# A change to a kernel

A Trainium2 kernel in raw Bass. Each change is traced through the code before it is run; then its result is given, and at the end why.

## The inputs

From the reference program:

~~~python
D_MODEL = 1024
BATCH = 1
SEQ = 256
DEPTH = 2
HEAD_DIM = 64
BRANCH_DIM = 512
CONV_CH = BRANCH_DIM
CONV_K = 3
ATT_HEADS = BRANCH_DIM // HEAD_DIM
ATT_DIM = ATT_HEADS * HEAD_DIM
RWKV_HEADS = BRANCH_DIM // HEAD_DIM
RWKV_DIM = RWKV_HEADS * HEAD_DIM
DECAY_LORA = 64
AAA_LORA = 64
GATE_LORA = 128
N_BRANCH = 3
MIX_DIM = CONV_CH + ATT_DIM + RWKV_DIM
MOBA_BLOCK = 256
MOBA_TOPK = 3
MOBA_Q_CHUNK = 32
ROPE_THETA = 10000.0
D_FF = 2816
N_EXPERTS = 8
EXPERT_TOPK = 2
MOE_ROWS = 256
LN_EPS = 1e-5
GN_EPS = 64e-5
DN_ALPHA = (2 * DEPTH) ** 0.25
DN_BETA = (8 * DEPTH) ** -0.25
N_DENSE = (DEPTH + 1) // 2
N_MOE = DEPTH // 2
IN_SPLITS = [CONV_CH] * 3 + [ATT_DIM] * 3 + [RWKV_DIM] * 3 + [DECAY_LORA, AAA_LORA, GATE_LORA] + [D_MODEL] * N_BRANCH
P_TOTAL = sum(IN_SPLITS)
SHIFT_DIM = 3 * RWKV_DIM + DECAY_LORA + AAA_LORA + GATE_LORA
kernel_name = "hybrid_conv_moba_rwkv7_deepnorm_moe"
_drawn_inputs = setup_inputs
def setup_inputs(seed: int = 0) -> dict:
    key = jax.random.key(seed)
    ks = jax.random.split(key, 32)
    n = lambda i, shape, s: jax.random.normal(ks[i], shape, jnp.float32) * s
    L = DEPTH
    return {
        "x": n(0, (BATCH, SEQ, D_MODEL), 1.0),
        "w_in": n(1, (L, D_MODEL, P_TOTAL), D_MODEL ** -0.5),
        "conv_w": n(2, (L, CONV_K, CONV_CH), CONV_K ** -0.5),
        "shift_mu": jax.random.uniform(ks[3], (L, SHIFT_DIM), jnp.float32),
        "decay_w0": jax.random.uniform(ks[4], (L, RWKV_DIM), jnp.float32, -4.0, 0.5),
        "decay_w2": n(5, (L, DECAY_LORA, RWKV_DIM), 0.1 * DECAY_LORA ** -0.5),
        "aaa_a0": n(6, (L, RWKV_DIM), 0.1),
        "aaa_w2": n(7, (L, AAA_LORA, RWKV_DIM), AAA_LORA ** -0.5),
        "gate_w2": n(8, (L, GATE_LORA, RWKV_DIM), GATE_LORA ** -0.5),
        "k_k": 1.0 + n(9, (L, RWKV_DIM), 0.1),
        "k_a": 1.0 + n(10, (L, RWKV_DIM), 0.1),
        "r_k": n(11, (L, RWKV_HEADS, HEAD_DIM), 0.1),
        "gn_g": 1.0 + n(12, (L, RWKV_DIM), 0.1),
        "gn_b": n(13, (L, RWKV_DIM), 0.02),
        "w_branch": n(14, (L, MIX_DIM, D_MODEL), BRANCH_DIM ** -0.5),
        "w_out": n(15, (L, D_MODEL, D_MODEL), D_MODEL ** -0.5 * DN_BETA),
        "ln1_g": 1.0 + n(16, (L, D_MODEL), 0.1),
        "ln1_b": n(17, (L, D_MODEL), 0.02),
        "ln2_g": 1.0 + n(18, (L, D_MODEL), 0.1),
        "ln2_b": n(19, (L, D_MODEL), 0.02),
        "ffn_w_gate": n(20, (N_DENSE, D_MODEL, D_FF), D_MODEL ** -0.5),
        "ffn_w_up": n(21, (N_DENSE, D_MODEL, D_FF), D_MODEL ** -0.5),
        "ffn_w_down": n(22, (N_DENSE, D_FF, D_MODEL), D_FF ** -0.5 * DN_BETA),
        "router_w": n(23, (N_MOE, D_MODEL, N_EXPERTS), D_MODEL ** -0.5),
        "moe_w_gate": n(24, (N_MOE, N_EXPERTS, D_MODEL, D_FF), D_MODEL ** -0.5),
        "moe_w_up": n(25, (N_MOE, N_EXPERTS, D_MODEL, D_FF), D_MODEL ** -0.5),
        "moe_w_down": n(26, (N_MOE, N_EXPERTS, D_FF, D_MODEL), D_FF ** -0.5 * DN_BETA),
    }
def setup_inputs(seed=0):
    import zlib
    import numpy as np
    out = dict(_drawn_inputs(seed))
    spreads = {}
    factors = {'decay_w2': 8.0, 'aaa_a0': 5.771, 'k_k': 8.0, 'k_a': 2.775, 'gn_g': 3.312, 'gn_b': 8.0}
    for name, (base, spread) in spreads.items():
        noise = np.random.default_rng([zlib.crc32(name.encode()), seed]).standard_normal(out[name].shape)
        drawn = base * np.exp(spread * noise) if base else spread * noise
        out[name] = __import__('jax').numpy.asarray(drawn.astype(out[name].dtype))
    for name, factor in factors.items():
        out[name] = (out[name] * factor).astype(out[name].dtype)
    return out
~~~

## The kernel

This version passes the check below. Parts that the changes do not touch are left out, as marked.

~~~python
import math
from contextlib import ExitStack
import numpy as np
import concourse.bass as bass
from concourse import mybir
F32 = mybir.dt.float32
F32R = mybir.dt.float32r
I32 = mybir.dt.int32
U32 = mybir.dt.uint32
ALU = mybir.AluOpType
ACT = mybir.ActivationFunctionType
AX = mybir.AxisListType
P = 128
T = 256
D = 1024
KD = D // P
NT = T // P
L = 2
HD = 64
BR = 512
BT = BR // P
DFF = 2816
NPAIR = DFF // (2 * P)
NE = 8
# ... lines 25 to 27 left out
UN = 2048
UD = 32
LEVELS = 7
C_ID, C_BLK, C_ROT, C_SI, C_LEV = 0, P, 2 * P, 3 * P, 5 * P
# ... lines 32 to 35 left out
R_TOP, R_EXP, R_IDX, R_GATE, R_ONE, R_TWO, R_MASK, R_POS, R_SUM, R_END = 0, 8, 10, 12, 16, 24, 32, 40, 48, 56
# ... lines 37 to 42 left out
SEGMENTS = (("lora", 4608, 1, 1), ("rkv", 3072, 6, 6), ("conv", 0, 6, 6), ("gate0", 4864, 4, 4), ("qkv", 1536, 6, 6),
            ("branch0", 0, 2, 4), ("gate1", 5888, 4, 4), ("branch1", 1, 2, 4),
            ("gate2", 6912, 4, 4), ("branch2", 2, 2, 4), ("out", 0, 4, 0))
RKV = (0, 2, 4, 1, 3, 5)
UNIT0 = {s[0]: sum(x[2] for x in SEGMENTS[:i]) for i, s in enumerate(SEGMENTS)}
JOB0 = {s[0]: sum(x[3] for x in SEGMENTS[:i]) for i, s in enumerate(SEGMENTS)}
MIX_UNITS = sum(s[2] for s in SEGMENTS)
MIX_JOBS = sum(s[3] for s in SEGMENTS)
FFN_UNITS = 3 * NPAIR
MOE_U0 = 2 * MIX_UNITS + FFN_UNITS
# ... lines 53 to 67 left out
    earlier = [y for y in range(x) if place_of(y) == place_of(x)]
# ... lines 69 to 73 left out
TIMELINE = (
    ("units", "lora", 0, 1), ("units", "rkv", 0, 1),
    ("shift", 6), ("lora_in",),
    ("units", "rkv", 1, 2), ("shift", 0), ("lora_w", 0), ("rate_w", 0),
    ("units", "rkv", 2, 3), ("shift", 1), ("ksq", 0), ("lora_a", 0), ("rate_a", 0), ("decay", 0), ("exps", 0),
    ("units", "rkv", 3, 4), ("ss", 0), ("knorm", 0), ("shift", 2),
    ("units", "rkv", 4, 5), ("spread", 0), ("kk", 0), ("spill",),
# ... lines 81 to 92 stand in the diff
    ("front", "qkv", 1), ("cu", 0, 1), ("back", "qkv", 1), ("cy", 0, 1), ("yrow", 0), ("decayed", 1),
    ("front", "qkv", 2), ("mean", 0), ("back", "qkv", 2), ("var", 0), ("tok", 1),
    ("front", "qkv", 3), ("scaled", 0), ("bonus", 1), ("back", "qkv", 3), ("rope", 0), ("scores", 1, 0),
# ... lines 96 to 111 stand in the diff
def trunk(nc, x, x_t, w_in, w_branch, w_out, w2, gate_w2, par, const, const_att, const_moe, ln_gb,
          router, ffn_gate, ffn_up, ffn_down, moe_gate, moe_up, moe_down, out):
    ctx = ExitStack()
    with ctx:
        place = {"at": -(-nc.sbuf_base // 64) * 64}
# ... lines 117 to 122 left out
        raw = [sb(f"raw{i}", [P, UN]) for i in range(3)]
        w_hi = [sb(f"w_hi{i}", [P, UN], F32R) for i in range(3)]
        w_lo = [sb(f"w_lo{i}", [P, UN], F32R) for i in range(3)]
        x_hi = sb("x_hi", [P, KD, T], F32R)
        x_lo = sb("x_lo", [P, KD, T], F32R)
        o_hi = sb("o_hi", [P, BT, T], F32R)
        o_lo = sb("o_lo", [P, BT, T], F32R)
# ... lines 130 to 134 left out
        small = sb("small", [P, 128])
        w2_s = sb("w2_s", [P, 2, BR])
        gw2_s = sb("gw2_s", [P, BR])
        dsh = sb("dsh", [P, 2, T])
        cat = sb("cat", [P, 3 * P])
        inv = sb("inv", [P, NT, 2, 2])
        arena = place["at"]
        rkvl = sb("rkvl", [P, 14, T])
        share = sb("share", [P, 12, T])
# ... lines 144 to 162 left out
        xf = sb("xf", [P, KD, T])
# ... lines 164 to 167 left out
        sel = sb("sel", [P, NT, 2, P], F32R)
        selt = sb("selt", [P, T], F32R)
        cmo = sb("cmo", [P, E_END])
        rt_s = sb("rt_s", [P, KD, NE])
        route = sb("route", [P, NT, R_END])
        idx = sb("idx", [P, NT, 8], U32)
        flag = sb("flag", [P, 2], I32)
        posm = sb("posm", [P, NT, NE])
        gsel = sb("gsel", [P, NT, NE])
# ... lines 177 to 184 left out
        W = [nc.alloc_psum_tensor(f"W{i}", [P, 512], F32) for i in range(3)]
        Y = [nc.alloc_psum_tensor(f"Y{i}", [P, 512], F32) for i in range(4)]
        E = nc.alloc_psum_tensor("E", [P, 512], F32)
# ... lines 188 to 191 left out
        strict = cst[:, C_SI:C_SI + P]
# ... lines 193 to 203 left out
        S = {}
        def sem(name):
            if name not in S:
                S[name] = ctx.enter_context(nc.semaphore(name))
            return S[name]
        raw_full = [sem(f"raw_full{i}") for i in range(3)]
# ... lines 210 to 215 left out
        hi_done, lo_done = sem("hi_done"), sem("lo_done")
# ... lines 217 to 222 left out
            def link(ins):
                n[0] += 1
                ins.then_inc(s, 1)
                eng.wait_ge(s, n[0])
# ... lines 227 to 229 left out
        def _(sp):
            def load(u, i, first, second):
                if u >= 3:
# ... lines 233 to 235 left out
                    sp.wait_ge(hi_done, split)
                    sp.wait_ge(lo_done, split)
                sp.dma_start(*first).then_inc(raw_full[u % 3], 16)
                sp.dma_start(*second).then_inc(raw_full[u % 3], 16)
            def load_cols(u, i, w, col):
                d = raw[u % 3][:].rearrange("p (k c) -> p k c", k=KD)
                s = w[:, bass.ds(col, 256)].rearrange("(k p) c -> p k c", p=P)
                load(u, i, (d[:, 0:4, :], s[:, 0:4, :]), (d[:, 4:8, :], s[:, 4:8, :]))
# ... lines 244 to 252 left out
            def pair_loads(u, i, wg, wu, wd, row_in, row_hid):
                with sp.Fori(1, NPAIR) as j:
                    load_gate_up(u + 2, i + j - 1, wg, wu, row_in, 256 * j)
# ... lines 256 to 264 stand in the diff
                    if kind == "out":
                        for q in range(n):
                            load_rows(u + q, 0, w_out[l], 256 * q)
                    elif kind.startswith("branch"):
                        for q in range(n):
                            load_rows(u + q, 0, w_branch[l, :, q * 512:(q + 1) * 512], where * BR, BT)
                    elif n % 3 == 0 and kind != "rkv":
                        with sp.Fori(0, n // 3) as i:
                            for s in range(3):
# ... lines 274 to 282 stand in the diff
                    load_gate_up(u, 0, ffn_gate, ffn_up, 0, 0)
                    load_gate_up(u + 1, 0, ffn_gate, ffn_up, 0, P)
                    pair_loads(u, 0, ffn_gate, ffn_up, ffn_down, 0, 0)
            def expert_loads(u, cold):
                def load_tile(x, e, c, src, k):
                    pl = place_of(x)
                    back, y = tile_before(x)
                    if isinstance(e, int) and e < back and not cold:
                        if pl[1]:
                            sp.wait_ge(sem("gated"), 8 * L)
                        else:
                            sp.wait_ge(lo_done, u - (u - 1 - pl[0]) % 3)
                    else:
                        done = u + FFN_UNITS * (e - back) + y + 1 + 6 * c
                        sp.wait_ge(lo_done, done if isinstance(done, int) else sp.to_reg(done))
# ... lines 298 to 326 left out
            sp.wait_ge(sem("flag_ready"), 1)
            with sp.If(sp.value_load(flag[0:1, 0:1], min_val=0, max_val=1)):
                expert_loads(END_U, True)
            sp.wait_ge(sem("out_ready"), 1)
            sp.dma_start(out[0:P, :], xtok[:, 0, :]).then_inc(sem("out_stored"), 16)
            for h in range(2):
                c = slice(h * 512, (h + 1) * 512)
                sp.wait_ge(sem("out_ready"), h + 2)
                sp.dma_start(out[P:2 * P, c], xtok[:, 1, c]).then_inc(sem("out_stored"), 16)
            sp.wait_ge(sem("out_stored"), 16 * 3)
        @block.tensor
        def _(pe):
# ... lines 339 to 342 left out
            def unit_ready(u, i=0):
                pe.wait_ge(lo_done, u + 1 + 3 * i)
# ... lines 345 to 348 left out
            def x_part(fresh, k, t=NT - 1):
                if fresh == 0:
                    if k % 2 == 0:
                        pe.wait_ge(sem("x_lo_ready"), k // 2 + 1)
                elif k % 4 == 0:
# ... lines 354 to 366 stand in the diff
                                   k == 0, k == KD - 1)
                if 1 in parts:
                    last.then_inc(w_used, 1)
            def branch_unit(l, b, u, j, parts=(0, 1)):
                if 0 in parts:
                    unit_ready(u)
                    pe.wait_ge(sem("o_hi_ready"), 3 * l + b + 1)
                    pe.wait_ge(sem("o_lo_ready"), 3 * l + b + 1)
# ... lines 375 to 383 left out
            def front(l, kind, q, part=0):
# ... lines 385 to 389 left out
            def back(l, kind, q):
                front(l, kind, q, 1)
            def out_part(l, q, u, t):
# ... lines 393 to 396 left out
                for k in range(2):
                    kk = 2 * q + k
# ... lines 399 to 416 left out
            def units(l, kind, a, b):
# ... lines 418 to 438 left out
                    pe.wait_ge(sem("w2_full"), 16 * (l + 1))
# ... lines 440 to 481 left out
            def scores(l, p, c):
# ... lines 483 to 487 left out
                    pe.wait_ge(sem("pass_done"), n)
# ... lines 489 to 498 left out
            def invert(l, p):
                if p:
                    pe.wait_ge(sem("o_lo_ready"), 3 * l + 2)
                untranspose(2 * l + p, 0)
# ... lines 503 to 508 left out
            def level(l, p, v):
# ... lines 510 to 570 left out
                pe.wait_ge(sem("gw2_full"), 16 * (l + 1))
# ... lines 572 to 706 left out
            def select_rows(half, banks):
                for k in range(4):
                    out_ap = tiles(banks[k // 2][:])[:, k % 2, :]
                    kk = slice((4 * half + k) * P, (4 * half + k + 1) * P)
# ... lines 711 to 832 left out
            def last_combine():
                pe.wait_ge(sem("selt_ready"), NE)
# ... lines 835 to 856 left out
            for t in range(NT):
                if t:
                    norm_transposes(2, t)
                pe.wait_ge(sem("xf_ready"), 2 * t + 2)
# ... lines 861 to 874 stand in the diff
                experts(END_U, NE)
                pe.wait_ge(sem("selt_ready"), 2 * NE)
            last_combine()
        @block.scalar
        def _(act):
# ... lines 880 to 886 stand in the diff
            def split_expert(u, x, e, n, c=0):
                act.wait_ge(landed[place_of(x)], full_at(x, n) + 16 * c)
                act.wait_ge(w_used, u + FFN_UNITS * e + x - 2 + 6 * c)
                A(w_hi[(u + x) % 3][:], landing(place_of(x))[:], ACT.Copy).then_inc(hi_done, 1)
# ... lines 891 to 896 left out
            def free_place(l, kind, q):
                if kind == "qkv" and q == 0:
                    act.wait_ge(sem("o_hi_ready"), 3 * l + 1)
                    act.wait_ge(sem("o_lo_ready"), 3 * l + 1)
                if kind in ("gate1", "gate2") and q == 0:
                    wait_jobs(act, l * MIX_JOBS + JOB0[f"branch{int(kind[-1]) - 1}"] + 4)
            def units(l, kind, a, b):
# ... lines 904 to 908 left out
            def front(l, kind, q):
                if kind != "lora" or l == 0:
                    split_hi(layer_unit(l) + UNIT0[kind] + q + 2)
            def back(l, kind, q):
# ... lines 913 to 916 left out
            def spill_stream(l):
                if l:
                    act.wait_ge(sem("xn_ready"), 4)
# ... lines 920 to 925 stand in the diff
                n = 2 * l + p
                act.wait_ge(sem("lora_done"), 2 * n + 1)
# ... lines 928 to 969 left out
            def cg(l, p, c):
# ... lines 971 to 973 left out
            def cu(l, p, c):
# ... lines 975 to 977 left out
            def yrow(l, p):
# ... lines 979 to 981 left out
            def mean(l, p):
# ... lines 983 to 985 left out
            def var(l, p):
# ... lines 987 to 990 left out
            def bonus(l, p):
# ... lines 992 to 1001 left out
            def copy_x(n, v):
                at = 2 * (LEVELS - 1) * n + 2 * v
                for c in range(NT):
                    act.wait_ge(sem("x_done"), at + c + 1)
                    A(xm[:, 4 * c:4 * c + 4, :], tiles(Y[c][:], 4), ACT.Copy).then_inc(sem("x_ready"), 1)
            def invert(l, p):
                copy_x(2 * l + p, 0)
            def level(l, p, v):
                n = 2 * l + p
                at = 2 * (LEVELS - 1) * n + 2 * (v - 1)
                for c in range(NT):
                    act.wait_ge(sem("mx_done"), at + c + 1)
                    A(mt[:, 4 * c:4 * c + 4, :], tiles(Y[c][:], 4), ACT.Copy).then_inc(sem("mx_ready"), 1)
# ... lines 1015 to 1022 left out
            def softmax(l, half):
# ... lines 1024 to 1030 left out
            def probs_t(l, part):
                for h in range(4 * part, 4 * part + 4):
                    act.wait_ge(sem("pt_done"), 8 * l + h + 1)
                    A(pr[:, h, :, :].rearrange("p s q -> p (s q)"), Y[h % 3][:, 0:3 * P], ACT.Copy).then_inc(sem("pt_ready"), 1)
            def att_out(l, part):
                if part == 0:
                    act.wait_ge(w_used, layer_unit(l) + UNIT0["branch0"] + 2)
# ... lines 1038 to 1053 stand in the diff
                    act.dma_start(w2_s[:], w2[1]).then_inc(sem("w2_full"), 16)
                    act.dma_start(gw2_s[:], gate_w2[1]).then_inc(sem("gw2_full"), 16)
            def msplit(l, half):
                for q in (2 * half, 2 * half + 1):
                    act.wait_ge(sem("gated"), 8 * l + 4 + q + 1)
                    c = slice(2 * q, 2 * q + 2)
                    A(x_hi[:, c, :], merged[:, c, :], ACT.Copy).then_inc(sem("mhi_ready"), 1)
# ... lines 1061 to 1069 left out
                if l:
                    act.dma_start(cmo[:], const_moe).then_inc(sem("cmo_full"), 16)
                    act.dma_start(rt_s[:], router).then_inc(sem("cmo_full"), 16)
            def ln_scale(m, t):
                if t == 0:
                    A(small[:, 52:53], small[:, 9:10], ACT.Sqrt)
                act.wait_ge(sem("ln_mean_ready"), NT * m + t + 1)
                rows, squares = (facc, xf[:, 0:4, :].rearrange("p k t -> p (k t)")) if m == 3 else (xtok, y_lo[:])
                link(A(squares, rows[:, t, :], ACT.Square, bias=small[:, 80 + 2 * t:81 + 2 * t],
                       accum_out=small[:, 81 + 2 * t:82 + 2 * t]))
                A(small[:, 50 + t:51 + t], small[:, 81 + 2 * t:82 + 2 * t], ACT.Sqrt, bias=small[:, 9:10], scale=1.0 / D)\
                    .then_inc(sem("ln_sd_ready"), 1)
            def ln_turned(m, t):
                dst, name = (xf, "xf_ready") if m == 2 else (x_hi, "x_hi_ready")
                for h in range(2):
                    act.wait_ge(sem("xnt_done"), 4 * m + 2 * t + h + 1)
                    A(dst[:, 4 * h:4 * h + 4, t * P:(t + 1) * P], tiles(Y[2 * t + h][:], 4), ACT.Copy).then_inc(sem(name), 1)
# ... lines 1087 to 1118 left out
            def experts(u, q, cold):
# ... lines 1120 to 1187 left out
                expert(NE - 1, q + NE - 1, False)
                return rows_out
            def last_rows_hi():
                for h, done, value in ((0, sem("left_done"), 1), (1, w_used, END_U)):
# ... lines 1192 to 1205 stand in the diff
                        "level": level, "cg": cg, "cu": cu, "yrow": yrow, "mean": mean, "var": var, "heads": heads,
                        "softmax": softmax, "probs_t": probs_t, "att_out": att_out, "osplit": osplit, "msplit": msplit,
                        "spill": spill_stream}
            for l in range(L):
                for name, *args in TIMELINE:
                    if name in handlers:
                        handlers[name](l, *args)
# ... lines 1213 to 1225 stand in the diff
                split_hi(MIX_UNITS + 1)
                split_hi(MIX_UNITS + 2)
                ln_scale(0, 1)
                ln_turned(0, 1)
# ... lines 1230 to 1240 left out
            act.wait_ge(sem("top_ready"), 1)
            A(route[:, :, R_EXP:R_EXP + 1], route[:, :, R_EXP:R_EXP + 1], ACT.Exp).then_inc(sem("gexp_ready"), 1)
# ... lines 1243 to 1245 left out
            act.wait_ge(sem("flag_ready"), 1)
            with act.If(act.value_load(flag[0:1, 0:1], min_val=0, max_val=1)):
                rows_out(NE - 1)
                experts(END_U, NE, True)
                act.wait_ge(w_used, END_U + NE * FFN_UNITS)
# ... lines 1251 to 1254 left out
        def _(pool):
            link = chained(pool, "pool_chain")
            nc.gpsimd.memset(small[:], 0.0).then_inc(sem("pool_zero"), 1)
# ... lines 1258 to 1262 left out
        def _(dve):
            link = chained(dve, "dve_chain")
            V = nc.vector
            def mark(ins, name, value):
                ins.then_inc(sem(name), 1)
                dve.wait_ge(sem(name), value)
            def split_lo(u, i=0):
                dve.wait_ge(hi_done, u + 1 + 3 * i)
                V.tensor_tensor(w_lo[u % 3][:], raw[u % 3][:], w_hi[u % 3][:].bitcast(F32), ALU.subtract)\
                    .then_inc(lo_done, 1)
            def split_expert(u, x, e, c=0):
                dve.wait_ge(hi_done, u + FFN_UNITS * e + x + 1 + 6 * c)
                r = (u + x) % 3
                V.tensor_tensor(w_lo[r][:], landing(place_of(x))[:], w_hi[r][:].bitcast(F32), ALU.subtract).then_inc(lo_done, 1)
            def units(l, kind, a, b):
# ... lines 1278 to 1282 left out
            def front(l, kind, q):
# ... lines 1284 to 1287 left out
            def back(l, kind, q):
# ... lines 1289 to 1308 left out
            def shift(l, q):
# ... lines 1310 to 1319 left out
            def conv(l, half):
# ... lines 1321 to 1333 left out
                mark(V.tensor_tensor(ch, ch, cb, ALU.mult), "conv_ready", 2 * l + half + 1)
# ... lines 1335 to 1353 left out
            def kk(l, p):
# ... lines 1355 to 1358 left out
            def prep(l, p):
# ... lines 1360 to 1376 left out
            def bonus(l, p):
# ... lines 1378 to 1383 left out
            def scores(l, p, c):
                n = 2 * l + p
                si = cst[:, C_SI:C_SI + 2 * P].unsqueeze(1).to_broadcast([P, 2, 2 * P])
                for u in range(4 * c, 4 * c + 4):
# ... lines 1388 to 1394 stand in the diff
                    mark(V.tensor_tensor(xt[:, 4 * c:4 * c + 4, :], mt[:, 4 * c:4 * c + 4, :],
                                         ident.unsqueeze(1).to_broadcast([P, 4, P]), ALU.add),
                         "xt_ready", 2 * LEVELS * n + c + 1)
                for c in range(NT):
                    mark(mask_level(n, 1, c), "mt_ready", 2 * (LEVELS - 1) * n + c + 1)
            def level(l, p, v):
# ... lines 1401 to 1408 left out
            def cy(l, p, c):
# ... lines 1410 to 1419 left out
            def mean(l, p):
# ... lines 1421 to 1423 left out
            def var(l, p):
# ... lines 1425 to 1427 left out
            def scaled(l, p):
# ... lines 1429 to 1438 left out
                mark(V.tensor_tensor(out_p, out_p, tiles(Y[2][:]), ALU.mult), "pass_done", n + 1)
            def rope(l, s):
                src = share[:, 2 * s:2 * s + 2, :]
# ... lines 1442 to 1446 left out
            def att_scores(l, part):
                dve.wait_ge(sem("cat_full"), 16)
# ... lines 1449 to 1457 left out
            def softmax(l, half):
# ... lines 1459 to 1465 left out
            def att_out(l, part):
                src, name, value = ((E, "o_half_ready", l + 1), (Y[3], "o_hi_ready", 3 * l + 2))[part]
                c = slice(2 * part, 2 * part + 2)
                dve.wait_ge(sem(name), value)
# ... lines 1470 to 1479 stand in the diff
                    c = slice(2 * q, 2 * q + 2)
                    V.tensor_tensor(x_lo[:, c, :], merged[:, c, :], x_hi[:, c, :].bitcast(F32), ALU.subtract)\
# ... lines 1482 to 1509 left out
            def turned_lo(m, t):
                for h in range(2):
                    dve.wait_ge(sem("x_hi_ready"), 4 * (m + 1) + 2 * t + h + 1)
                    part = slice(4 * h, 4 * h + 4), slice(t * P, (t + 1) * P)
                    V.tensor_tensor(x_lo[:, part[0], part[1]], tiles(Y[2 * t + h][:], 4),
                                    x_hi[:, part[0], part[1]].bitcast(F32), ALU.subtract).then_inc(sem("x_lo_ready"), 1)
# ... lines 1516 to 1522 left out
            def hid_lo(g, nt, at=0):
                dve.wait_ge(sem("hhi_ready"), g + 1)
                V.tensor_tensor(o_lo[:, at:at + 2, 0:nt * P], tiles(W[2][:])[:, :, 0:nt * P],
                                o_hi[:, at:at + 2, 0:nt * P].bitcast(F32), ALU.subtract).then_inc(sem("hlo_ready"), 1)
# ... lines 1527 to 1541 left out
            def rows_lo(n, half, banks):
                dve.wait_ge(sem("rows_hi"), n + half + 1)
                for i in range(2):
                    c = slice(4 * half + 2 * i, 4 * half + 2 * i + 2)
                    last = V.tensor_tensor(x_lo[:, c, :], tiles(banks[i][:]), x_hi[:, c, :].bitcast(F32), ALU.subtract)
# ... lines 1547 to 1589 stand in the diff
                def hid_of(x, e, m, c=0, n=512):
                    dve.wait_ge(sem("sil_made"), m + 1)
                    dve.wait_ge(w_used, used(x, e, c))
# ... lines 1593 to 1595 left out
                    V.tensor_tensor(h, s, W[1][:, 0:n], ALU.mult).then_inc(sem("hid_made"), 1)
                def turned_lo(m, n=4):
                    dve.wait_ge(sem("turned_hi"), m + 1)
                    V.tensor_tensor(o_lo[:, 0:n, 0:P], tiles(W[2][:], 4)[:, 0:n, :], o_hi[:, 0:n, 0:P].bitcast(F32),
                                    ALU.subtract).then_inc(sem("turned_lo"), 1)
# ... lines 1601 to 1647 left out
                def rows_out(n):
                    dve.wait_ge(sem("yrows_hi"), n + 1)
                    for h in range(2):
                        c = slice(h * 512, (h + 1) * 512)
                        last = V.tensor_tensor(y_lo[:, c], Y[h][:], y_hi[:, c].bitcast(F32), ALU.subtract)
                    last.then_inc(sem("yrows_ready"), 1)
                if cold:
                    split_expert(u, 0, 0)
# ... lines 1656 to 1665 stand in the diff
                    expert(2 * i + 1, 2 * i + q + 1, True, 2 * i + q + 2)
                expert(NE - 2, q + NE - 2, True)
                expert(NE - 1, q + NE - 1, False)
                return rows_out, accumulate
            def last_rows_lo():
                for h in range(2):
                    c = slice(h * 512, (h + 1) * 512)
                    dve.wait_ge(sem("last_rows_hi"), h + 1)
                    V.tensor_tensor(y_lo[:, c], Y[h][:], y_hi[:, c].bitcast(F32), ALU.subtract).then_inc(sem("last_rows_lo"), 1)
            def last_accumulate(t):
                for h, bank in enumerate(((Y[2], Y[3]), (E, W[2]))[t]):
                    part = facc[:, t, h * 512:(h + 1) * 512]
                    dve.wait_ge(sem("last_comb_done"), 2 * t + h + 1)
# ... lines 1679 to 1694 stand in the diff
                for name, *args in TIMELINE:
                    if name in handlers:
                        handlers[name](l, *args)
                dve.wait_ge(sem("xres_full"), 16 * (l + 1))
# ... lines 1699 to 1711 stand in the diff
                split_lo(MIX_UNITS + 1)
                layer_norm(0, 1, MIX_UNITS)
# ... lines 1714 to 1717 left out
                layer_norm(1, 0, 0)
                layer_norm(1, 1, layer_unit(1))
# ... lines 1720 to 1726 stand in the diff
                accumulate(NE - 1, NE - 1)
                experts(END_U, NE, 1, True)
# ... lines 1729 to 1750 left out
def kernel(**inputs):
# ... lines 1752 to 1756 left out
    conv = a["conv_w"]
# ... lines 1758 to 1760 left out
    w2 = np.zeros((L, P, 2, BR), np.float32)
# ... lines 1762 to 1781 left out
~~~

## The check

Each version is built for the chip and then run in the instruction-level simulator with its race detector on. The run must end, and the outputs must be finite and agree with the reference within bounds. A version can fail by a data race, a semaphore race, a deadlock, NaN or inf, wrong values, a read of memory that it has not written, or a refusal by the build. The simulator fills memory that was never written with NaN and refuses most reads of bytes that still belong to an earlier tile.

## Change 1, to the kernel above

~~~diff
--- before.py
+++ after.py
@@ -81,12 +81,12 @@
     ("units", "rkv", 5, 6), ("prep", 0), ("decayed", 0),
     ("units", "conv", 0, 1), ("tok", 0), ("bonus", 0),
     ("front", "conv", 1), ("scores", 0, 0), ("back", "conv", 1), ("scores", 0, 1),
-    ("units", "conv", 2, 3), ("invert", 0), ("shift", 3),
+    ("masks", 0), ("units", "conv", 2, 3), ("invert", 0), ("shift", 3),
     ("units", "conv", 3, 4), ("level", 0, 1), ("lora_w", 1), ("rate_w", 1), ("shift", 4),
     ("units", "conv", 4, 5), ("level", 0, 2), ("lora_a", 1), ("rate_a", 1), ("ksq", 1), ("decay", 1), ("exps", 1),
     ("units", "conv", 5, 6), ("level", 0, 3), ("ss", 1), ("knorm", 1), ("shift", 5),
     ("units", "gate0", 0, 1), ("level", 0, 4), ("spread", 1), ("kk", 1), ("conv", 0),
-    ("units", "gate0", 1, 2), ("level", 0, 5), ("conv", 1), ("osplit", 0),
+    ("units", "gate0", 1, 2), ("level", 0, 5), ("conv", 1), ("osplit", 0, 0), ("osplit", 0, 1),
     ("units", "gate0", 2, 3), ("level", 0, 6), ("prep", 1),
     ("front", "gate0", 3), ("cg", 0, 0), ("back", "gate0", 3), ("cu", 0, 0),
     ("front", "qkv", 0), ("cy", 0, 0), ("back", "qkv", 0), ("cg", 0, 1),
@@ -96,16 +96,17 @@
     ("front", "qkv", 4), ("scores", 1, 1), ("back", "qkv", 4), ("rope", 1),
     ("front", "qkv", 5), ("rope", 2), ("back", "qkv", 5), ("rope", 3),
     ("front", "branch0", 0), ("heads",), ("back", "branch0", 0), ("att_scores", 0),
-    ("front", "branch0", 1), ("att_scores", 1), ("back", "branch0", 1),
-    ("units", "gate1", 0, 1), ("softmax", 0), ("units", "gate1", 1, 2), ("softmax", 1),
-    ("front", "gate1", 2), ("probs_t", 0), ("back", "gate1", 2), ("probs_t", 1), ("att_out", 0),
-    ("front", "gate1", 3), ("att_out", 1), ("back", "gate1", 3),
-    ("front", "branch1", 0), ("invert", 1), ("back", "branch1", 0), ("level", 1, 1), ("level", 1, 2),
-    ("front", "branch1", 1), ("level", 1, 3), ("level", 1, 4), ("back", "branch1", 1), ("level", 1, 5), ("level", 1, 6),
-    ("front", "gate2", 0), ("cg", 1, 0), ("back", "gate2", 0), ("cu", 1, 0),
-    ("front", "gate2", 1), ("cy", 1, 0), ("back", "gate2", 1), ("cg", 1, 1),
-    ("front", "gate2", 2), ("cu", 1, 1), ("back", "gate2", 2), ("cy", 1, 1), ("yrow", 1),
-    ("front", "gate2", 3), ("mean", 1), ("back", "gate2", 3), ("var", 1), ("scaled", 1), ("osplit", 2),
+    ("front", "branch0", 1), ("att_scores", 1), ("softmax", 0), ("back", "branch0", 1),
+    ("front", "gate1", 0), ("softmax", 1), ("back", "gate1", 0),
+    ("front", "gate1", 1), ("probs_t", 0), ("back", "gate1", 1), ("probs_t", 1),
+    ("front", "gate1", 2), ("att_out", 0), ("back", "gate1", 2), ("att_out", 1), ("masks", 1),
+    ("units", "gate1", 3, 4), ("invert", 1), ("level", 1, 1), ("level", 1, 2),
+    ("front", "branch1", 0), ("level", 1, 3), ("level", 1, 4), ("back", "branch1", 0), ("level", 1, 5), ("level", 1, 6),
+    ("front", "branch1", 1), ("cg", 1, 0), ("back", "branch1", 1), ("cu", 1, 0),
+    ("front", "gate2", 0), ("cy", 1, 0), ("osplit", 2, 0), ("back", "gate2", 0), ("cg", 1, 1),
+    ("front", "gate2", 1), ("cu", 1, 1), ("back", "gate2", 1), ("cy", 1, 1), ("yrow", 1),
+    ("front", "gate2", 2), ("mean", 1), ("back", "gate2", 2), ("var", 1),
+    ("front", "gate2", 3), ("scaled", 1), ("back", "gate2", 3), ("osplit", 2, 1),
     ("units", "branch2", 0, 1), ("msplit", 0), ("units", "branch2", 1, 2), ("msplit", 1), ("units", "out", 0, 4),
 )
 SHIFT_ORDER = {e[1]: i for i, e in enumerate(e for e in TIMELINE if e[0] == "shift")}
@@ -256,9 +257,19 @@
                     load_gate_up(u + 3, i + j - 1, wg, wu, row_in, 256 * j + P)
                     load_rows(u + 4, i + j - 1, wd, row_hid + 256 * j - 256)
                 load_rows(u + 2, i + NPAIR - 1, wd, row_hid + 256 * (NPAIR - 1))
-            for k in range(4):
+            def load_x(k):
                 c = slice(2 * k, 2 * k + 2)
                 sp.dma_start(xf[:, c, :], x_t[:, c, :]).then_inc(sem(f"x_full{k}"), 16)
+            def load_first_half(k, full):
+                d = raw[0][:].rearrange("p (k c) -> p k c", k=KD)
+                s = w_in[0][:, SEGMENTS[0][1]:SEGMENTS[0][1] + 256].rearrange("(k p) c -> p k c", p=P)
+                sp.dma_start(d[:, k:k + 4, :], s[:, k:k + 4, :]).then_inc(sem(full), 16)
+            load_x(0)
+            load_first_half(0, "first_full0")
+            load_x(1)
+            load_first_half(4, "first_full1")
+            load_x(2)
+            load_x(3)
             for l in range(L):
                 for kind, where, n, _ in SEGMENTS:
                     u = layer_unit(l) + UNIT0[kind]
@@ -274,9 +285,13 @@
                                 load_cols(u + s, i, w_in[l], where + 256 * s + 768 * i)
                     else:
                         for q in range(n):
-                            load_cols(u + q, 0, w_in[l], where + 256 * (RKV[q] if kind == "rkv" else q))
+                            if u + q:
+                                load_cols(u + q, 0, w_in[l], where + 256 * (RKV[q] if kind == "rkv" else q))
                             if u + q == 1:
                                 sp.dma_start(prm[:], par).then_inc(sem("prm_full"), 16)
+                            if u + q == 2:
+                                sp.dma_start(w2_s[:], w2[0]).then_inc(sem("w2_full"), 16)
+                            if u + q == 3:
                                 sp.dma_start(cst[:], const).then_inc(sem("cst_full"), 16)
                 u = layer_unit(l) + MIX_UNITS
                 if l == 0:
@@ -354,13 +369,18 @@
                     pe.wait_ge(sem("x_lo_ready"), 4 * fresh + 2 * t + k // 4 + 1)
             def proj_unit(u, j, fresh=None, parts=(0, 1)):
                 if 0 in parts:
-                    unit_ready(u)
+                    if u:
+                        unit_ready(u)
+                    else:
+                        pe.wait_ge(sem("first_lo"), 1)
                     job_bank(j)
                 bank = tiles(W[j % 3][:])
                 wh, wl = (w[u % 3][:].rearrange("p (k c) -> p k c", k=KD) for w in (w_hi, w_lo))
                 for m in parts:
                     c = slice(m * P, (m + 1) * P)
                     for k in range(KD):
+                        if u == 0 and m == 0 and k == KD // 2:
+                            unit_ready(0)
                         if fresh is not None and m == 0:
                             x_part(fresh, k)
                         last = mm3(bank[:, m, :], (wh[:, k, c], wl[:, k, c]), (x_hi[:, k, :], x_lo[:, k, :]),
@@ -861,14 +881,14 @@
                 for k in range(KD):
                     last = nc.tensor.matmul(W[0][:, t * NE:(t + 1) * NE], xf[:, k, t * P:(t + 1) * P], rt_s[:, k, :],
                                             start=k == 0, stop=k == KD - 1)
-            last.then_inc(sem("logits_done"), 1)
+                last.then_inc(sem("logits_done"), 1)
             pe.wait_ge(sem("mask_ready"), 1)
             ones, m0, m1 = cmo[:, E_ONE:E_ONE + P], route[:, 0, R_MASK:R_MASK + NE], route[:, 1, R_MASK:R_MASK + NE]
             nc.tensor.matmul(W[1][:, 32:40], strict, m0, start=True, stop=True)
             nc.tensor.matmul(W[1][:, 40:48], ones, m0, start=True, stop=False)
-            nc.tensor.matmul(W[1][:, 40:48], strict, m1, start=False, stop=True)
+            nc.tensor.matmul(W[1][:, 40:48], strict, m1, start=False, stop=True).then_inc(sem("place_done"), 1)
             nc.tensor.matmul(W[1][:, 48:56], ones, m0, start=True, stop=False)
-            nc.tensor.matmul(W[1][:, 48:56], ones, m1, start=False, stop=True).then_inc(sem("place_done"), 1)
+            nc.tensor.matmul(W[1][:, 48:56], ones, m1, start=False, stop=True).then_inc(sem("counts_done"), 1)
             combine = experts(MOE_U0, 0)
             with pe.If(pe.value_load(flag[0:1, 0:1], min_val=0, max_val=1)):
                 combine(NE - 1)
@@ -880,7 +900,7 @@
             link = chained(act, "act_chain")
             A = nc.scalar.activation
             def split_hi(u, i=0):
-                act.wait_ge(raw_full[u % 3], UD * (u // 3 + 1 + i))
+                act.wait_ge(raw_full[u % 3], UD * (u // 3 + (1 if u % 3 else 0) + i))
                 if u >= 3:
                     act.wait_ge(w_used, u - 2 + 3 * i)
                 A(w_hi[u % 3][:], raw[u % 3][:], ACT.Copy).then_inc(hi_done, 1)
@@ -920,6 +940,9 @@
                     act.dma_start(spill.rearrange("(n p) d -> p n d", p=P), xtok[:]).then_inc(sem("spilled"), 16)
             def lora_in(l):
                 act.wait_ge(sem("shifted"), 7 * l + SHIFT_ORDER[6] + 1)
+                if l == 0:
+                    act.dma_start(gw2_s[:], gate_w2[0]).then_inc(sem("gw2_full"), 16)
+                    act.dma_start(cat[:], const_att).then_inc(sem("cat_full"), 16)
                 link(A(rkvl[0:64, 12, :], rkvl[0:64, 12, :], ACT.Tanh))
                 A(rkvl[:, 13, :], rkvl[:, 13, :], ACT.Sigmoid).then_inc(sem("lora_in_ready"), 1)
             def rate_w(l, p):
@@ -1038,16 +1061,17 @@
                 act.wait_ge(sem("att_done"), 2 * l + part + 1)
                 src, name = ((E, "o_half_ready"), (Y[3], "o_hi_ready"))[part]
                 A(o_hi[:, 2 * part:2 * part + 2, :], tiles(src[:]), ACT.Copy).then_inc(sem(name), 1)
-            def osplit(l, b):
+            def osplit(l, b, part):
                 src = rkvl if b else share
                 if b == 0:
-                    act.wait_ge(sem("conv_ready"), 2 * l + 2)
+                    act.wait_ge(sem("conv_ready"), 2 * l + part + 1)
                     act.wait_ge(w_used, layer_unit(l))
                 else:
-                    act.wait_ge(sem("pass_done"), 2 * l + 2)
+                    act.wait_ge(sem("pass_done"), 2 * l + part + 1)
                     act.wait_ge(w_used, layer_unit(l) + UNIT0["branch1"] + 2)
-                A(o_hi[:], src[:, 0:BT, :], ACT.Copy).then_inc(sem("o_hi_ready"), 1)
-                if b == 0:
+                c = slice(2 * part, 2 * part + 2)
+                A(o_hi[:, c, :], src[:, c, :], ACT.Copy).then_inc(sem("o_hi_ready" if part else "o_first_ready"), 1)
+                if b == 0 or part == 0:
                     return
                 act.dma_start(gb[:], ln_gb[2 * l]).then_inc(sem("gb_full"), 16)
                 if l == 0:
@@ -1192,14 +1216,18 @@
                     act.wait_ge(done, value)
                     A(y_hi[:, h * 512:(h + 1) * 512], Y[h][:], ACT.Copy).then_inc(sem("last_rows_hi"), 1)
             act.wait_ge(sem("eps_ready"), 1)
-            for k in range(4):
+            def x_high(k):
                 c = slice(2 * k, 2 * k + 2)
                 act.wait_ge(sem(f"x_full{k}"), 16)
                 A(x_hi[:, c, :], xf[:, c, :], ACT.Copy).then_inc(sem("x_hi_ready"), 1)
-            act.dma_start(w2_s[:], w2[0]).then_inc(sem("w2_full"), 16)
-            act.dma_start(gw2_s[:], gate_w2[0]).then_inc(sem("gw2_full"), 16)
-            act.dma_start(cat[:], const_att).then_inc(sem("cat_full"), 16)
-            split_hi(0)
+            x_high(0)
+            act.wait_ge(sem("first_full0"), 16)
+            A(w_hi[0][:, 0:UN // 2], raw[0][:, 0:UN // 2], ACT.Copy).then_inc(sem("first_hi"), 1)
+            x_high(1)
+            act.wait_ge(sem("first_full1"), 16)
+            A(w_hi[0][:, UN // 2:UN], raw[0][:, UN // 2:UN], ACT.Copy).then_inc(hi_done, 1)
+            x_high(2)
+            x_high(3)
             split_hi(1)
             handlers = {"units": units, "front": front, "back": back, "lora_in": lora_in, "rate_w": rate_w, "rate_a": rate_a,
                         "exps": exps, "ksq": ksq, "knorm": knorm, "decayed": decayed, "tok": tok, "bonus": bonus, "invert": invert,
@@ -1213,13 +1241,13 @@
                 ln_scale(2 * l, 0)
                 if l:
                     ln_turned(2, 0)
-                    split_expert(MOE_U0, 0, 0, 0)
+                    ln_scale(2, 1)
                     A(xs_hi[:, 0, :], xtok[:, 0, :], ACT.Copy).then_inc(sem("xs_hi_ready"), 1)
-                    ln_scale(2, 1)
-                    split_expert(MOE_U0, 1, 0, 0)
+                    ln_turned(2, 1)
                     act.wait_ge(sem("xn_ready"), 6)
                     A(xs_hi[:, 1, :], xtok[:, 1, :], ACT.Copy).then_inc(sem("xs_hi_ready"), 1)
-                    ln_turned(2, 1)
+                    split_expert(MOE_U0, 0, 0, 0)
+                    split_expert(MOE_U0, 1, 0, 0)
                     continue
                 split_hi(MIX_UNITS)
                 ln_turned(0, 0)
@@ -1388,7 +1416,7 @@
                     dve.wait_ge(sem("score_done"), 8 * n + u + 1)
                     mark(V.tensor_tensor(sc[:, u].rearrange("p (b s) t -> p b (s t)", b=2), tiles(Y[(1 + u) % 4][:]), si, ALU.mult),
                          "score_ready", 8 * n + u + 1)
-            def invert(l, p):
+            def masks(l, p):
                 n = 2 * l + p
                 for c in range(NT):
                     link(mask_level(n, 0, c))
@@ -1470,10 +1498,15 @@
                 last = V.tensor_tensor(o_lo[:, c, :], tiles(src[:]), o_hi[:, c, :].bitcast(F32), ALU.subtract)
                 if part:
                     last.then_inc(sem("o_lo_ready"), 1)
-            def osplit(l, b):
-                dve.wait_ge(sem("o_hi_ready"), 3 * l + b + 1)
-                V.tensor_tensor(o_lo[:], (rkvl if b else share)[:, 0:BT, :], o_hi[:].bitcast(F32), ALU.subtract)\
-                    .then_inc(sem("o_lo_ready"), 1)
+            def osplit(l, b, part):
+                c = slice(2 * part, 2 * part + 2)
+                if part:
+                    dve.wait_ge(sem("o_hi_ready"), 3 * l + b + 1)
+                else:
+                    dve.wait_ge(sem("o_first_ready"), 2 * l + b // 2 + 1)
+                last = V.tensor_tensor(o_lo[:, c, :], (rkvl if b else share)[:, c, :], o_hi[:, c, :].bitcast(F32), ALU.subtract)
+                if part:
+                    last.then_inc(sem("o_lo_ready"), 1)
             def msplit(l, half):
                 for q in (2 * half, 2 * half + 1):
                     dve.wait_ge(sem("mhi_ready"), 4 * l + q + 1)
@@ -1547,43 +1580,45 @@
                 last.then_inc(sem("rows_ready"), 1)
             def last_down(u, i, g, nt):
                 hid_lo(g + NPAIR - 1, nt, 2)
-            def routing():
-                dve.wait_ge(sem("logits_done"), 1)
+            def cols(a, n=NE):
+                return route[:, :, a:a + n]
+            def each(a):
+                return cols(a, 1).to_broadcast([P, NT, NE])
+            def top_experts(t):
+                dve.wait_ge(sem("logits_done"), t + 1)
+                top, logits = route[:, t, R_TOP:R_TOP + 8], W[0][:, t * NE:(t + 1) * NE]
+                link(V.max(top, logits))
+                return V.max_index(idx[:, t, :], top, logits)
+            def places():
                 i8 = cmo[:, E_I8:E_I8 + NE].unsqueeze(1).to_broadcast([P, NT, NE])
-                def cols(a, n=NE):
-                    return route[:, :, a:a + n]
-                def each(a):
-                    return cols(a, 1).to_broadcast([P, NT, NE])
-                for t in range(NT):
-                    last = V.max(route[:, t, R_TOP:R_TOP + 8], W[0][:, t * NE:(t + 1) * NE])
-                link(last)
-                for t in range(NT):
-                    last = V.max_index(idx[:, t, :], route[:, t, R_TOP:R_TOP + 8], W[0][:, t * NE:(t + 1) * NE])
-                V.tensor_tensor(cols(R_EXP, 1), cols(R_TOP + 1, 1), cols(R_TOP, 1), ALU.subtract).then_inc(sem("top_ready"), 1)
-                dve.wait_ge(sem("top_ready"), 1)
+                link(top_experts(1))
                 link(V.tensor_copy(cols(R_IDX, 2), idx[:, :, 0:2]))
                 V.tensor_tensor(cols(R_ONE), i8, each(R_IDX), ALU.is_equal)
                 link(V.tensor_tensor(cols(R_TWO), i8, each(R_IDX + 1), ALU.is_equal))
-                mark(V.tensor_tensor(cols(R_MASK), cols(R_ONE), cols(R_TWO), ALU.add), "mask_ready", 1)
+                V.tensor_tensor(cols(R_MASK), cols(R_ONE), cols(R_TWO), ALU.add).then_inc(sem("mask_ready"), 1)
+                V.tensor_tensor(cols(R_EXP, 1), cols(R_TOP + 1, 1), cols(R_TOP, 1), ALU.subtract).then_inc(sem("top_ready"), 1)
+                dve.wait_ge(sem("mask_ready"), 1)
+                dve.wait_ge(sem("place_done"), 1)
+                place = W[1][:, 32:48].rearrange("p (t e) -> p t e", t=NT)
+                link(V.scalar_tensor_tensor(posm[:], place, 1.0, cols(R_MASK), ALU.add, ALU.mult))
+            def overflow():
+                dve.wait_ge(sem("counts_done"), 1)
+                link(V.reduce_max(small[:, 48:49], W[1][:, 48:56], AX.X))
+                mark(V.tensor_scalar(flag[:, 0:1], small[:, 48:49], P + 0.5, None, ALU.is_gt), "flag_ready", 1)
+            def gates():
                 dve.wait_ge(sem("gexp_ready"), 1)
                 link(V.tensor_scalar(cols(R_GATE, 1), cols(R_EXP, 1), 1.0, None, ALU.add))
                 link(V.reciprocal(cols(R_GATE, 1), cols(R_GATE, 1)))
                 link(V.tensor_tensor(cols(R_GATE + 1, 1), cols(R_EXP, 1), cols(R_GATE, 1), ALU.mult))
                 V.tensor_tensor(cols(R_ONE), cols(R_ONE), each(R_GATE), ALU.mult)
                 link(V.tensor_tensor(cols(R_TWO), cols(R_TWO), each(R_GATE + 1), ALU.mult))
-                V.tensor_tensor(gsel[:], cols(R_ONE), cols(R_TWO), ALU.add)
-                dve.wait_ge(sem("place_done"), 1)
-                place = W[1][:, 32:48].rearrange("p (t e) -> p t e", t=NT)
-                link(V.scalar_tensor_tensor(cols(R_POS), place, 1.0, cols(R_MASK), ALU.add, ALU.mult))
-                link(V.tensor_scalar(posm[:], cols(R_POS), -1.0, None, ALU.add))
-                link(V.reduce_max(small[:, 48:49], W[1][:, 48:56], AX.X))
-                mark(V.tensor_scalar(flag[:, 0:1], small[:, 48:49], P + 0.5, None, ALU.is_gt), "flag_ready", 1)
+                link(V.tensor_tensor(gsel[:], cols(R_ONE), cols(R_TWO), ALU.add))
             def experts(u, q, part, cold):
                 iota = cmo[:, E_IOTA + part * P:E_IOTA + (part + 1) * P]
                 def select(e):
                     for t in range(NT):
                         for i in range(2):
-                            last = V.tensor_scalar(sel[:, t, i, :], iota, posm[:, t, bass.ds(e + i, 1)], None, ALU.is_equal)
+                            last = V.tensor_scalar(sel[:, t, i, :], iota, 1.0, posm[:, t, bass.ds(e + i, 1)], ALU.add, ALU.is_equal)
                     last.then_inc(sem("sel_ready"), 2)
                 def used(x, e, c=0):
                     return u + FFN_UNITS * e + x + 1 + 6 * c
@@ -1656,10 +1691,14 @@
                     split_expert(u, 1, 0)
                 select(0)
                 if not cold:
+                    overflow()
+                    split_expert(u, 0, 0)
                     split_expert(u, 1, 0)
                 rows_lo(q, 0, (Y[2], Y[3]))
                 rows_lo(q, 1, (Y[0], Y[1]))
                 split_expert(u, 2, 0)
+                if not cold:
+                    gates()
                 head(0, CHUNKS * q)
                 with dve.Fori(0, NE // 2 - 1) as i:
                     expert(2 * i, 2 * i + q, True)
@@ -1679,16 +1718,25 @@
                     link(V.scalar_tensor_tensor(part, bank[:], gsel[:, t, NE - 1:NE], part, ALU.mult, ALU.add,
                                                 accum_out=small[:, 56 + 2 * t + h:57 + 2 * t + h]))
                 negative_mean(3, t)
-            for k in range(4):
+            def x_low(k):
                 dve.wait_ge(sem("x_hi_ready"), k + 1)
                 c = slice(2 * k, 2 * k + 2)
                 V.tensor_tensor(x_lo[:, c, :], xf[:, c, :], x_hi[:, c, :].bitcast(F32), ALU.subtract)\
                     .then_inc(sem("x_lo_ready"), 1)
-            split_lo(0)
+            x_low(0)
+            dve.wait_ge(sem("first_hi"), 1)
+            V.tensor_tensor(w_lo[0][:, 0:UN // 2], raw[0][:, 0:UN // 2], w_hi[0][:, 0:UN // 2].bitcast(F32), ALU.subtract)\
+                .then_inc(sem("first_lo"), 1)
+            x_low(1)
+            dve.wait_ge(hi_done, 1)
+            V.tensor_tensor(w_lo[0][:, UN // 2:UN], raw[0][:, UN // 2:UN], w_hi[0][:, UN // 2:UN].bitcast(F32), ALU.subtract)\
+                .then_inc(lo_done, 1)
+            x_low(2)
+            x_low(3)
             split_lo(1)
             dve.wait_ge(sem("prm_full"), 16)
             handlers = {"units": units, "front": front, "back": back, "shift": shift, "conv": conv, "decay": decay, "knorm": knorm,
-                        "kk": kk, "prep": prep, "bonus": bonus, "scores": scores, "invert": invert, "level": level, "cy": cy,
+                        "kk": kk, "prep": prep, "bonus": bonus, "scores": scores, "masks": masks, "level": level, "cy": cy,
                         "mean": mean, "var": var, "scaled": scaled, "rope": rope, "att_scores": att_scores, "softmax": softmax,
                         "att_out": att_out, "osplit": osplit, "msplit": msplit}
             for l in range(L):
@@ -1699,13 +1747,13 @@
                 layer_norm(2 * l, 0, 0)
                 if l:
                     layer_norm(2, 1, MOE_U0)
+                    link(top_experts(0))
                     mark(V.tensor_scalar(facc[:], xtok[:], ALPHA, None, ALU.mult), "facc_ready", 1)
                     for t in range(NT):
                         dve.wait_ge(sem("xs_hi_ready"), t + 1)
                         dve.wait_ge(sem("xnt_done"), 4 * 2 + 2 * t + 2)
                         V.tensor_tensor(xs_lo[:, t, :], xtok[:, t, :], xs_hi[:, t, :].bitcast(F32), ALU.subtract)\
                             .then_inc(sem("xs_ready"), 1)
-                    split_expert(MOE_U0, 0, 0)
                     continue
                 split_lo(MIX_UNITS)
                 turned_lo(0, 0)
@@ -1720,7 +1768,7 @@
                 turned_lo(1, 0)
                 turned_lo(1, 1)
                 split_lo(layer_unit(1) + 1)
-            routing()
+            places()
             rows_out, accumulate = experts(MOE_U0, 0, 0, False)
             with dve.If(dve.value_load(flag[0:1, 0:1], min_val=0, max_val=1)):
                 rows_out(NE - 1)
~~~

### Trace

1. Hunks in order.
 - TIMELINE: `masks` is split from `invert`, `osplit` takes a part, and the attention, gate1 and branch1 entries move.
 - SP: x and unit 0 loads interleave under `first_full0/1`. The w2 and cst loads move.
 - PE `proj_unit`: unit 0 starts on `first_lo`.
 - PE routing: `logits_done` is raised once per t, and `place_done` is split from `counts_done` (banks W[0], W[1]).
 - ACT: new `split_hi` count, gw2/cat DMAs in `lora_in`, halved `osplit`, new start, reordered layer-1 tail.
 - DVE: `masks`, halved `osplit`, `routing` cut into `top_experts`, `places`, `overflow` and `gates`, `select` with +1, new start.

2. Start of unit 0. SP fills raw[0] k 0..3 (columns 0..1023) under `first_full0` and k 4..7 under `first_full1`. ACT writes `w_hi[0][:, 0:UN // 2]` and raises `first_hi`; DVE waits for it, writes the matching w_lo and raises `first_lo`. PE at m=0, k=0..3 reads columns below 1024 after `first_lo`. At k=4, `unit_ready(0)` waits lo_done >= 1, raised by the second half. For m=1 both halves are ready. x_hi_ready and x_lo_ready still count 1..4, and `x_part` waits 1 at k=0, 2 at k=2 and so on. Closed.

3. Does the raw_full count still fit? Unit 0 no longer raises raw_full[0]. For u=3 the wait is 32*(1+0)=32, its first pair of DMAs. For u=6 it is 64. For u=1 it is 32*(0+1)=32 and for u=4 it is 64, as before. For u=3 with i=2 (unit 9) it is 32*3=96, the third load of slot 0. Expert tiles wait on `landed[...]` with `full_at`, whose lines are left out; no finding can rest on them.

4. SP constants. Lora is u=0, so `if u + q` skips its load. rkv has u=1: unit 1 then par, unit 2 then w2_s, unit 3 then cst. Unit 3 needs the unit 0 splits, which need no cst, so no cycle shows. PE waits `w2_full` 16*(l+1). The layer 1 reload of w2_s and gw2_s is issued by ACT in osplit(0,2,1) after `pass_done` 2. cat and gw2 are now issued in `lora_in(0)`; DVE `att_scores` waits cat_full and PE waits gw2_full. Closed.

5. Halved osplit. ACT part 0 of b=0 waits conv_ready 2l+1, and part 1 waits 2l+2. `o_first_ready` is raised twice per layer, and DVE waits 2l + b//2 + 1: 1 and 2 for l=0, 3 and 4 for l=1. o_hi_ready rises only on part 1, so PE's 3l+b+1 is unchanged. o_lo_ready also rises on part 1, and the Trainium skill gives ScalarE and VectorE strict FIFO queues. That `conv` half h fills tiles 2h and 2h+1 of share lies in left-out lines.
 For b=2 part 0, ACT waits pass_done 2l+1 and w_used through branch1 unit 1. On PE, `("back", "branch1", 1)` precedes gate2, so the wait is met and o_hi is free.

6. masks and invert. For p=1, masks follow att_out 1 on DVE. att_out(l,1) waits o_hi_ready 3l+2, which ACT raised after att_done 2l+2, so PE has finished both attention outputs. PE `invert(1)` waits o_lo_ready 3l+2, raised before masks. DVE masks read sc, written by DVE itself under score_ready. ACT's printed part of the handler dictionary has `invert`, DVE's has `masks`, and unknown names are skipped. No cycle.

7. Softmax and gate1 move. softmax 0 sits after att_scores 1 on every engine and before back branch0 1. PE needs softmax results only from probs_t 0. att_out part 0 on ACT waits for branch0 units 0 and 1, which PE ends at back branch0 1, earlier than att_out in the list. For gate1 and gate2 at q=0, `free_place` waits four branch jobs, all listed before. No deadlock shows in printed lines.

8. Layer 1 tail, deadlock. DVE runs layer_norm(2,1), then `top_experts(0)` waits logits_done 1. PE raises that after t=0, needing xf_ready 2 from ACT `ln_turned(2, 0)`, which comes before `ln_scale(2, 1)`. ACT then turns t=1, and PE raises logits_done 2 for `places`. DVE's split_expert 0 now runs in experts; ACT has produced its hi half before. `gates` waits gexp_ready, which needs only top_ready, raised in `places`. No cycle.

9. Values. Old posm was (place+1)*mask-1 compared with iota. New posm is (place+1)*mask compared with iota+1. A masked row at place 5 gives 6 = 5+1; an unmasked row gives 0, which never equals iota+1 >= 1. An immediate and a [P,1] pointer scalar in one `tensor_scalar` fit: two tensor ports are not needed. gsel is linked inside `gates`, before the expert loop. Left-out readers of posm cannot be judged. `overflow` reads W[1] columns 48..55 before rows_lo raises rows_ready, ahead of the experts' reuse of W[1].

10. Does the earlier `place_done` leave PE and DVE together in one bank? PE issues:
 - columns 32..39 from m0;
 - columns 40..47 in two matmuls, the second with `.then_inc(sem("place_done"), 1)`;
 - then `matmul(W[1][:, 48:56], ones, m0, start=True...)` and the m1 matmul, raising counts_done.
 W[1] is [P, 512] fp32, 2048 bytes: one bank. DVE in `places` does `dve.wait_ge(sem("place_done"), 1)` and reads `W[1][:, 32:48]`. Its wait for counts_done comes only in `overflow`, after `places` and `select(0)`. Thus the read and the two later matmuls are unordered, on the same bank and all four quadrants. The bytes differ (columns 32..47 against 48..55), but the Trainium skill's PSUM page says disjoint columns in one bank and quadrant still collide, and that semaphores must guard by bank. Before the change, place_done sat on the last of these matmuls.

11. The same question for logits. `last.then_inc(sem("logits_done"), 1)` now fires after t=0. `top_experts(0)` reads W[0] columns 0..7 with `V.max` and `max_index`. PE for t=1 writes W[0] columns 8..15, waiting only xf_ready 4. That comes from ACT's `ln_turned(2, 1)`, fed by DVE's layer_norm before `top_experts(0)`, not after it. No edge runs from the max reads to the t=1 matmuls. They may be apart in time, since transposes and two ACT copies lie between, but nothing orders them.

12. Weighing. Start, counts, osplit and the timeline close on printed waits. Two PSUM bank overlaps remain. W[0] in step 11 is met first and is missing an order, though distant in time. W[1] in step 10 is close in time, with PE's next two matmuls directly behind the increment. The bytes are disjoint, so values would be right if only bytes were compared, which leaves real doubt. The forecast is a PSUM bank conflict reported as a race.

Verdict before the run: it fails with a data race (chance of passing: 42 in 100).

### Result

The version failed with a data race.

~~~text
PsumBankConflict: PSUM bank conflict (core 0): PE WRITE(W0) and the earlier DVE READ(W0) both use PSUM bank 0, partitions 0-31, and nothing orders them: the earlier instruction is DVE instruction #699 and engine PE is only synchronized with DVE instructions through #697.
Prior Instruction I-14985 : DVE MaxIndex wait:S[dve_chain]>=133 out=[dt.uint32@idx_101_set:[[16, 128], [1, 8]]] in=[dt.float32@route_100_set:[[112, 128], [1, 8]], dt.float32@W0_set:[[512, 128], [1, 8]]]  update:S[dve_chain]++1
Current Instruction I-7287 :  PE Matmult wait:S[xf_ready]>=4 out=[dt.float32@W0_set+8:[[512, 128], [1, 8]]] in=[dt.float32@rt_s_99_set:[[64, 128], [1, 8]], dt.float32@xf_91_set+128:[[2048, 128], [1, 128]]] start_tensor_calc=True stop_tensor_calc=False tile_size=(128, 128) tile_position=(0, 0) 
  Fi
~~~

## Trying a fix

Step 11 found it: PE's `Matmult` for t=1 (xf_ready>=4, W0+8) has no order after DVE #699, the `MaxIndex` on W0; PE knows DVE only through #697. Separate banks keep the early start. Step 10's W[1] slip gets the same cure.

~~~diff
--- before.py
+++ after.py
@@ -880,5 +880,5 @@
                 pe.wait_ge(sem("xf_ready"), 2 * t + 2)
                 for k in range(KD):
-                    last = nc.tensor.matmul(W[0][:, t * NE:(t + 1) * NE], xf[:, k, t * P:(t + 1) * P], rt_s[:, k, :],
+                    last = nc.tensor.matmul(W[t][:, t * NE:(t + 1) * NE], xf[:, k, t * P:(t + 1) * P], rt_s[:, k, :],
                                             start=k == 0, stop=k == KD - 1)
                 last.then_inc(sem("logits_done"), 1)
@@ -888,6 +888,6 @@
             nc.tensor.matmul(W[1][:, 40:48], ones, m0, start=True, stop=False)
             nc.tensor.matmul(W[1][:, 40:48], strict, m1, start=False, stop=True).then_inc(sem("place_done"), 1)
-            nc.tensor.matmul(W[1][:, 48:56], ones, m0, start=True, stop=False)
-            nc.tensor.matmul(W[1][:, 48:56], ones, m1, start=False, stop=True).then_inc(sem("counts_done"), 1)
+            nc.tensor.matmul(W[0][:, 48:56], ones, m0, start=True, stop=False)
+            nc.tensor.matmul(W[0][:, 48:56], ones, m1, start=False, stop=True).then_inc(sem("counts_done"), 1)
             combine = experts(MOE_U0, 0)
             with pe.If(pe.value_load(flag[0:1, 0:1], min_val=0, max_val=1)):
@@ -1587,5 +1587,5 @@
             def top_experts(t):
                 dve.wait_ge(sem("logits_done"), t + 1)
-                top, logits = route[:, t, R_TOP:R_TOP + 8], W[0][:, t * NE:(t + 1) * NE]
+                top, logits = route[:, t, R_TOP:R_TOP + 8], W[t][:, t * NE:(t + 1) * NE]
                 link(V.max(top, logits))
                 return V.max_index(idx[:, t, :], top, logits)
@@ -1604,5 +1604,5 @@
             def overflow():
                 dve.wait_ge(sem("counts_done"), 1)
-                link(V.reduce_max(small[:, 48:49], W[1][:, 48:56], AX.X))
+                link(V.reduce_max(small[:, 48:49], W[0][:, 48:56], AX.X))
                 mark(V.tensor_scalar(flag[:, 0:1], small[:, 48:49], P + 0.5, None, ALU.is_gt), "flag_ready", 1)
             def gates():
~~~

The t=1 logits go to W[1] while DVE reads W[0]; the counts go to W[0] while DVE reads places in W[1]. `mask_ready` follows both linked index searches, so both banks are free for the later matmuls. The risk is a left-out expert line that writes W[0] before `overflow` has read it; `rows_ready` follows `overflow`, so that is unlikely. A fault elsewhere, hidden by the first, weighs more. Chance of passing: 80 in 100.

The patched version passed the check.

The run confirms that the two bank exchanges together pass the check; the W[0] move for the counts was not tested alone, and the patched version was not run on a chip. The patch cures the fault by separate banks and gives up neither early increment. A PE wait for `top_experts(0)` before the t=1 matmuls would also order the pair, at the cost of their overlap. That left-out expert lines leave W[0] alone until `overflow` has read it was a guess.

## Why change 1 failed

The deciding rule is on the Trainium skill's PSUM page: guard by bank × quadrant, since disjoint columns of one bank still collide. In the kernel before the change, one `logits_done` after the whole t loop kept the DVE reads behind every logits matmul, and `place_done` on the last counts matmul did the same for W[1].

On a chip the unordered pair is a real hazard: the page gives wrong data and error 1004 if the accesses overlap. Whether they would overlap here is not run.

The trace in hindsight. Step 11 decided it: it names the exact pair with no edge, and step 12 says it is met first, though it calls the W[1] pair closer in time. The result settles step 12's doubt whether disjoint bytes in one bank are reported. The second fault, W[1] in step 10, follows from the same rule but was not reported, as the run stopped earlier; the patched version does not have it, since the counts go to W[0]. Step 3 calls the load of unit 9 the third of slot 0; it is the third that `raw_full[0]` counts but the fourth into `raw[0]`, and the count of 96 stands. Steps 3, 5, 7 and 11 lean partly on left-out lines (`full_at`, `conv`, `probs_t` on PE, `norm_transposes`), as does step 6 on `mask_level`.

To carry over. When a semaphore is moved earlier so a reader can start before the remaining matmuls, check whether those matmuls write the same PSUM bank and quadrant as the read, even in other columns, and whether any wait orders them.
